# A change to a kernel

A Trainium2 kernel in raw Bass. Each change is traced through the code before it is run; then its result is given, and at the end why.

## The inputs

From the reference program:

~~~python
D_MODEL = 1024
BATCH = 1
SEQ = 128
DEPTH = 1
DEC_BATCH = 1
DEC_SEQ = 256
PAST_LEN = 128
GRID_W = 64
EPS = 1e-6
D_RNN = 1024
LRU_BLOCKS = 16
LRU_BLOCK = D_RNN // LRU_BLOCKS
CONV_WIDTH = 4
LRU_C = 8.0
N_HEADS = 8
Q_LORA = 384
KV_LORA = 256
NOPE_DIM = 64
ROPE_DIM = 32
QK_DIM = NOPE_DIM + ROPE_DIM
V_DIM = 64
ROPE_BASE = 10000.0
Q_BLOCK = 128
N_BRANCHES = 2
IN_WIDTH = 2 * D_RNN + Q_LORA + KV_LORA + ROPE_DIM + N_BRANCHES * D_MODEL
SPLITS = (D_RNN, 2 * D_RNN, 2 * D_RNN + Q_LORA, 2 * D_RNN + Q_LORA + KV_LORA, 2 * D_RNN + Q_LORA + KV_LORA + ROPE_DIM)
N_GROUPS = 4
EXPERTS_PER_GROUP = 4
N_EXPERTS = N_GROUPS * EXPERTS_PER_GROUP
TOP_K_IN_GROUP = 2
D_EXPERT = 512
kernel_name = 'hybrid_rglru_mla_hmoe_diffusion_step'
~~~

The reference program's inputs, by name, type and shape:

~~~text
x_prompt: float32 [1, 128, 1024]
x_sample: float32 [1, 256, 1024]
cache_mla_ckv: float32 [1, 1, 128, 256]
cache_mla_krope: float32 [1, 1, 128, 32]
state_rglru: float32 [1, 1, 2, 1024]
c: float32 [1, 1024]
c_ctx: float32 [1024]
norm1_g: float32 [1, 1024]
norm2_g: float32 [1, 1024]
w_mod: float32 [1, 1024, 6144]
b_mod: float32 [1, 6144]
w_in: float32 [1, 1024, 4768]
conv_w: float32 [1, 4, 1024]
conv_b: float32 [1, 1024]
lru_wa: float32 [1, 2, 16, 64, 64]
lru_ba: float32 [1, 2, 1024]
lru_wx: float32 [1, 2, 16, 64, 64]
lru_bx: float32 [1, 2, 1024]
lru_lam: float32 [1, 2, 1024]
q_a_norm: float32 [1, 384]
kv_a_norm: float32 [1, 256]
w_uq: float32 [1, 384, 768]
w_uk: float32 [1, 256, 512]
w_uv: float32 [1, 256, 512]
q_norm: float32 [1, 96]
k_norm: float32 [1, 96]
w_o_rnn: float32 [1, 1024, 1024]
w_o_mla: float32 [1, 512, 1024]
w_out: float32 [1, 1024, 1024]
router_wg: float32 [1, 1024, 4]
router_bg: float32 [1, 4]
router_we: float32 [1, 1024, 16]
router_be: float32 [1, 16]
exp_w1: float32 [1, 16, 1024, 512]
exp_w3: float32 [1, 16, 1024, 512]
exp_w2: float32 [1, 16, 512, 1024]
~~~

## The kernel

This version passes the check below. Parts that the changes do not touch are left out, as marked.

~~~python
from contextlib import ExitStack
import concourse.bass as bass
from concourse import mybir
ALU = mybir.AluOpType
ACT = mybir.ActivationFunctionType
AX = mybir.AxisListType
F32 = mybir.dt.float32
F32R = mybir.dt.float32r
I32 = mybir.dt.int32
P = 128
D = 1024
KT = D // P
CTX, LAT = 128, 256
NTOK = CTX + LAT
NT = NTOK // P
PADTOK = NTOK + 2
LAT0 = CTX + 2
H, NOPE, ROPE, QK, V = 8, 64, 32, 96, 64
QL, KVL = 384, 256
CK = KVL + ROPE
LRU_C = 8.0
EPS = 1e-6
NE, NG, EG, HID = 16, 4, 4, 512
NR = NG + NE
T = 96
ROUNDS = -(-NTOK // T)
CREDIT = 1
PAIRS = NE // 2
HB = HID // P
C_G, C_Q, C_KV, C_GATE = D, 2 * D, 2 * D + QL, 2 * D + QL + CK
BASE = 16512
PIECE = 2
PIECES = KT // PIECE
ALLP = 6 * PIECES
PRING = 4
SLOT = 4096
RING = 4
SEGS = ((0, 0, CTX), (1, CTX, NTOK))
PSEGS = ((0, CTX, 0), (CTX, NTOK, 2))
BMOD, N1, N2, CVEC, CONVW, CONVB, NVA = 0, 48, 56, 64, 80, 112, 120
BA, BX, LAM, STATE, NVB = 0, 16, 32, 48, 64
SH1, SC1, G1, SH2, SC2, G2 = (8 * i for i in range(6))
K_ID, K_UP, K_IOTA, K_ROPE, K_FIRST, K_THR, NK = 0, P, 2 * P, 2 * P + T, 2 * P + T + 64, 2 * P + T + 68, 2 * P + T + 68 + ROUNDS
SETS, BATCH = 8, 4
UNITS = [(h, q) for h in range(H) for q in range(NT)]
def stream_plan():
    plan = [("mod", c) for c in range(4)]
    plan += [("xrnn", 0), ("xrnn", 1), ("qlat", 0), ("kvlat", 0)]
    plan += [("mod", c) for c in range(4, 12)]
    plan += [("uq", 0), ("ukv", 0), ("grnn", 0), ("grnn", 1)]
    plan += [("gate", 0), ("gate", 1), ("ornn", 0), ("ornn", 1), ("gate", 2), ("gate", 3), ("omla", 0)]
    plan += [("wout", 0), ("wout", 1)]
    return plan
# ... lines 54 to 94 left out
def split_plan():
    spread = lambda name, groups: [((name, q), g) for q, g in enumerate(groups)]
    plan = spread("y", [("score", i) for i in (0, 2, 4, 6)]) + spread(("ornn", 0), [("score", i) for i in (9, 12, 15, 18)])
    plan += spread("hT", [("ornn", b) for b in range(4)]) + spread(("ornn", 1), [("ornn", b) for b in range(4)])
    plan += spread("yatt", [("ornn", b) for b in range(4, 8)]) + spread(("gate", 2), [("ornn", b) for b in range(4, 8)])
    plan += spread(("gate", 3), [("gate", b) for b in range(8, 12)]) + spread(("omla", 0), [("gate", b) for b in range(12, 16)])
    plan += spread(("wout", 0), [("omla", b) for b in range(3, 7)]) + spread(("wout", 1), [("mix", (1, 0))] * 4)
    return plan
MIX = [(0, 0), (1, 0), (0, 1), (1, 1), (2, 0), (2, 1)]
SPLIT_SLOTS = {("ornn", 0): (2, 3), ("ornn", 1): (0, 1), ("gate", 2): (2, 3), ("gate", 3): (0, 1),
               ("omla", 0): (2, 3), ("wout", 0): (0, 1), ("wout", 1): (2, 3)}
def hybrid_step(nc, io, y_prompt, y_sample, new_ckv, new_krope, new_state):
# ... lines 107 to 115 left out
    with ExitStack() as ctx:
        floats = 53200
        mem = nc.alloc_sbuf_tensor_at("mem", [P, floats], F32, offset=BASE)
        banks = [ctx.enter_context(nc.psum_tensor(f"bank{b}", [P, 512], F32)) for b in range(8)]
        def sem(name):
            return ctx.enter_context(nc.semaphore(name))
        top = [0]
        def take(n):
            at = top[0]
            top[0] += -(-n // 8) * 8
            assert top[0] <= floats, top[0]
            return at
        def view(at, *dims):
            n = 1
            for d in dims:
                n *= d
            ap = mem[:, at:at + n]
            if len(dims) == 2:
                ap = ap.rearrange("p (a b) -> p a b", a=dims[0])
            if len(dims) == 3:
                ap = ap.rearrange("p (a b c) -> p a b c", a=dims[0], b=dims[1])
            return ap
# ... lines 138 to 152 left out
        at_x = top[0]
        x = view(take(NT * D), NT, D)
        at_hT = take(KT * NTOK)
# ... lines 156 to 194 left out
        ident = const[:, K_ID:K_ID + P]
        upper = const[:, K_UP:K_UP + P]
        iota = const[:, K_IOTA:K_IOTA + T]
# ... lines 198 to 217 left out
        def small(*dims):
            n = 1
            for d in dims:
                n *= d
            at[0] += n
            assert at[0] <= tmp_at + H * QK
            return view(at[0] - n, *dims)
# ... lines 225 to 233 left out
        pcur, ccur = (small(2, NT) for _ in range(2))
# ... lines 235 to 237 left out
        late = ring_at[1:]
        def rounded(name, at, *dims):
            n = 1
            for d in dims:
                n *= d
            full = nc.alloc_sbuf_tensor_at(name, [P, n], F32R, offset=BASE + 4 * at)
            ap = full[:, :]
            if len(dims) == 2:
                ap = ap.rearrange("p (a b) -> p a b", a=dims[0])
            return ap
        ring_r = [[rounded(f"ring_r{b}_{q}", ring_at[b] + SLOT // 4 * q, SLOT // 4) for q in range(4)] for b in range(RING)]
        def blocks_r(name, at, blocks):
            return [rounded(f"{name}{q}", at + 2 * NTOK * q, 2, NTOK) for q in range(blocks // 2)]
# ... lines 251 to 259 left out
        def hi_by(name):
            return "pool" if name in ("y", ("ornn", 0)) else "act"
        def lo_by(name):
            return "pool" if name in SPLIT_SLOTS or name == "y" else "dve"
# ... lines 264 to 268 left out
        def split_parts(name, q):
            if name in SPLIT_SLOTS:
                lo_slot, hi_slot = SPLIT_SLOTS[name]
                return view(ring_at[lo_slot] + SLOT // 4 * q, SLOT // 4), ring_r[hi_slot][q], ring_r[lo_slot][q]
            whole, hi, lo = {"y": (y, y_hi, y_lo), "hT": (hT, hT_hi, hT_lo), "yatt": (yatt, yatt_hi, yatt_lo)}[name]
            if name == "yatt":
                return whole[:, q, :], hi[q // 2][:, q % 2, :], lo[q // 2][:, q % 2, :]
            return whole[:, 2 * q:2 * q + 2, :], hi[q], lo[q]
        ones_r, upper_r, sel = (rounded(n, a, *d) for n, a, d in zip(("ones_r", "upper_r", "sel"), exact_at, ((P,), (P,), (NT, NE))))
        def piece_of(p):
            j, q = p // PIECES, p % PIECES
            if j < 4:
                return view(raw_at[j % 3], KT, HID)[:, PIECE * q:PIECE * q + PIECE, :]
            hf, m2 = q // 2, q % 2
            return view(raw_at[j % 3], HB, D)[:, 2 * m2:2 * m2 + 2, 512 * hf:512 * hf + 512]
        w_hi = [rounded(f"w_hi{i}", late[0] + 1024 * i, PIECE, HID) for i in range(PRING)]
        w_lo = [rounded(f"w_lo{i}", late[1] + 1024 * i, PIECE, HID) for i in range(PRING)]
        xe_hi = [rounded(f"xe_hi{u}", late[2] + KT * T * u, KT, T) for u in range(2)]
        xe_lo = [rounded(f"xe_lo{u}", late[2] + KT * T * (2 + u), KT, T) for u in range(2)]
        assert KT * T * 4 <= SLOT
        h2_hi = rounded("h2_hi", at_y, NT, D)
        h2_lo = rounded("h2_lo", at_xc, NT, D)
        at = [0]
        def after(n, end):
            start = at[0]
            at[0] += -(-n // 8) * 8
            assert at[0] <= end
            return start
        at[0] = at_kl + NT * D
        he_hi = [rounded(f"he_hi{u}", after(HB * T, at_qln), HB, T) for u in range(2)]
        at[0] = late[2] + KT * T * 4
        he_lo = [rounded(f"he_lo{u}", after(HB * T, late[2] + SLOT), HB, T) for u in range(2)]
        at[0] = at_qln
        ye_hi = [rounded(f"ye_hi{u}", after(D, moe_end), D)[0:T] for u in range(2)]
        ye_lo = [rounded(f"ye_lo{u}", after(D, moe_end), D)[0:T] for u in range(2)]
        at[0] = extra_at + 2 * SLOT
        S = [rounded(f"S{u}", after(NT * T, at_x), NT, T) for u in range(2)]
        SWT = [rounded(f"ST{u}", after(NTOK, at_x), NTOK)[0:T] for u in range(2)]
        wcur = [rounded(f"wcur{u}", after(2 * NT, at_x), NT, 2) for u in range(2)]
        comb2 = rounded("comb2", after(2 * NT * (NE + 2), at_x), NT * (NE + 2), 2)
        comb2 = comb2.rearrange("p (t n) two -> p t n two", t=NT)
        wslot = [view(after(1, at_x), 1)[0:T] for u in range(2)]
        row = [view(a, D)[0:T] for a in (at_hT, at_hT + D)]
        hid = [view(a, HID)[0:T] for a in (at_hT + 2 * D, at_hT + 2 * D + HID)]
        def slot_of(key):
            return SPLIT_SLOTS[key][0] if key in SPLIT_SLOTS else chunk_no[key] % RING
        def chunk_ap(key):
            kind, _ = key
            at0 = ring_at[slot_of(key)]
            if kind in ("mod", "xrnn", "grnn", "gate", "ornn", "wout"):
                return view(at0, KT, 512)
            if kind == "qlat":
                return view(at0, KT, QL)
            if kind == "kvlat":
                return view(at0, KT, CK)
            if kind == "uq":
                return view(at0, 3, H * QK)
            if kind == "ukv":
                return view(at0, 4, 512)
            return view(at0, 4, D)
# ... lines 329 to 342 left out
        def slot_free(slot, n):
            before = [m for m in range(n) if slot in (slot_of(chunks[m]), SPLIT_SLOTS.get(chunks[m], (0, -1))[1])]
            return chunk_end[before[-1]] if before else None
        def loads(n):
            return sum(2 if k[0] == "ukv" else 1 for k in chunks[:n + 1] if slot_of(k) == slot_of(chunks[n]))
        def done(kind, which):
            return group_no[(kind, which)] + 1
        def out_of(kind, which):
            who, c = emptied_by[group_no[(kind, which)]]
            return freed[who], c
# ... lines 353 to 369 left out
        work_raw, work_sq, work_root, work_ready = (sem(n) for n in ("work_raw", "work_sq", "work_root", "work_ready"))
        qkT_ready, nmax_ready, exp_ready, prob_ready, pT_ready, yatt_ready = (sem(n) for n in (
            "qkT_ready", "nmax_ready", "exp_ready", "prob_ready", "pT_ready", "yatt_ready"))
        diag_ready, bc_ready, gate_ready, merged_ready, x_ready = (sem(n) for n in (
            "diag_ready", "bc_ready", "gate_ready", "merged_ready", "x_ready"))
        scale2_ready, h2T_low, h2T_high, sel_ready, exact_ready, route_exp = (sem(n) for n in (
            "scale2_ready", "h2T_low_ready", "h2T_high_ready", "sel_ready", "exact_ready", "route_exp"))
        final = sem("final")
        stored = sem("stored")
        e_loaded = [sem(f"{w}_loaded") for w in ("w1a", "w3a", "w1b", "w3b", "w2a", "w2b")]
        hi_ready, lo_ready, piece_used, xhi_ready, yhi_ready, h2hi_ready = (sem(n) for n in (
            "hi_ready", "lo_ready", "piece_used", "xhi_ready", "yhi_ready", "h2hi_ready"))
        S_ready, gathered, xe_ready, sil_ready, he_ready = (sem(n) for n in (
            "S_ready", "gathered", "xe_ready", "sil_ready", "he_ready"))
        g_out, t_done, h_done, ht_out = (sem(n) for n in ("rows_ready", "rows_turned", "hidden_turned", "heT_ready"))
        swt_done = [sem(f"map_turned{u}") for u in range(2)]
        ye_ready, sc_done, swt_ready, pos_cur, acc_step, pos_round = (sem(n) for n in (
            "ye_ready", "scattered", "swt_ready", "pos_cur", "acc_step", "pos_round"))
        hehi_ready = sem("hehi_ready")
        block = ctx.enter_context(nc.Block())
        @block.sync
        def _(sp):
            w_in = io["w_in"][0].rearrange("(f p) n -> p f n", p=P)
            w_mod = io["w_mod"][0].rearrange("(f p) n -> p f n", p=P)
            o_rnn = io["w_o_rnn"][0].rearrange("(f p) n -> p f n", p=P)
            w_out = io["w_out"][0].rearrange("(f p) n -> p f n", p=P)
            for n, (kind, c) in enumerate(chunks):
                slot = slot_of((kind, c))
                if slot_free(slot, n) is not None:
# ... lines 399 to 421 left out
            def expert_chunk(j, e):
                dst = raw_at[j % 3]
                if j < 4:
                    src = (io["exp_w1"] if j % 2 == 0 else io["exp_w3"])[0, bass.ds(e + j // 2, 1)]
                    sp.dma_start(view(dst, KT, HID), src.rearrange("e (f p) n -> p (e f) n", p=P)).then_inc(e_loaded[j], 16)
                else:
                    src = io["exp_w2"][0, bass.ds(e + j - 4, 1)]
                    sp.dma_start(view(dst, HB, D), src.rearrange("e (f p) n -> p (e f) n", p=P)).then_inc(e_loaded[j], 16)
            def expert_pair(k, e):
                for j in range(6):
                    sp.wait_ge(lo_ready, ALLP * k + PIECES * (j - 2))
                    expert_chunk(j, e)
# ... lines 434 to 449 left out
        def _(pool):
# ... lines 451 to 462 left out
            def spread(dst, name, n):
                src = io[name][0].rearrange("(a n) -> a n", a=1)
                pool.dma_start(dst, src.to_broadcast([P, n])).then_inc(row_in, 16)
# ... lines 466 to 473 left out
            for n in split_order:
# ... lines 475 to 485 left out
                pool.wait_ge(hi_made[hi_by(name)], hi_count[(name, q)])
                pool.tensor_tensor(lo, whole, hi.bitcast(F32), ALU.subtract).then_inc(lo_made["pool"], 1)
            pool.wait_ge(filled, done("mix", (NT - 1, 1)))
            pool.memset(acc, 0.0).then_inc(acc_step, 1)
        @block.scalar
        def _(act):
            steps = [0]
            def chain(ins):
                steps[0] += 1
                ins.then_inc(act_chain, 1)
                act.wait_ge(act_chain, steps[0])
            def full(kind, which):
                act.wait_ge(filled, done(kind, which))
            act.dma_start(const, io["consts"]).then_inc(const_in, 16)
            va_row, vb_row = mem[0:NVA, at_qln:at_qln + P], mem[0:NVB, at_qln + P:at_qln + 2 * P]
            def rows(dst, lo, ap):
                src = ap.rearrange("(r n) -> r n", n=P)
                act.dma_start(dst[lo:lo + src.shape[0], :], src).then_inc(vec_in, 16)
# ... lines 504 to 527 left out
            for n, (kind, which, who) in enumerate(plan):
                b = banks[n % 8]
                for m in beside[(kind, which)]:
# ... lines 531 to 539 left out
                    else:
                        act.wait_ge(*out_of("pv", len(UNITS) - 1))
                    act.activation(hi, whole, ACT.Copy).then_inc(hi_made["act"], 1)
                if who == "act":
                    act.wait_ge(filled, n + 1)
                if kind == "mod":
                    if which >= 2:
                        act.wait_ge(filled, done("modT", which - 2))
                    act.activation(mrow[which % 2], b[0:2, :], ACT.Copy).then_inc(freed["act"], 1)
                if kind == "xrnn":
                    j = which
                    if j >= 2:
                        act.wait_ge(conv_done, j - 1)
                    act.activation(xpad[j % 2][:, 1:1 + CTX], b[:, 0:CTX], ACT.Copy).then_inc(xpad_ready, 1)
                    act.activation(xpad[j % 2][:, 1 + LAT0:1 + PADTOK], b[:, CTX:NTOK], ACT.Copy).then_inc(freed["act"], 1)
                elif kind in ("qlat", "kvlat"):
                    act.wait_ge(filled, n + 1)
# ... lines 557 to 581 left out
                elif kind == "qlT":
                    act.activation(qlT[:, which, :], b[:, 0:NTOK], ACT.Copy).then_inc(freed["act"], 1)
                elif kind == "ckvT":
                    act.activation(ckvT[:, which, :], b[:, :], ACT.Copy).then_inc(freed["act"], 1)
                elif kind == "uq":
                    t, hf = which
# ... lines 588 to 591 left out
                    act.activation(work[:, t % 2, 4 * hf:4 * hf + 4, :], b[:, 0:4 * QK].rearrange("p (h d) -> p h d", d=QK),
                                   ACT.Copy).then_inc(freed["act"], 1)
                elif kind == "uk":
                    w = which + 3
                    act.wait_ge(filled, done("qkT", (w - 2, 1)))
                    act.activation(work[:, w % 2, :, 0:NOPE], b[:, :].rearrange("p (h d) -> p h d", d=NOPE),
                                   ACT.Copy).then_inc(freed["act"], 1)
                elif kind == "uv":
                    act.activation(values[:, which, :], b[:, :], ACT.Copy).then_inc(freed["act"], 1)
                if (kind == "uq" and which[1] == 1) or kind == "uk":
                    w = which[0] if kind == "uq" else which + 3
                    act.wait_ge(work_sq, w + 1)
                    act.activation(rsh[:, w, :], ssh[:, w, :], ACT.Sqrt, scale=1.0 / QK, bias=eps).then_inc(work_root, 1)
                elif kind == "qkT":
                    w, hf = which
                    src = b[0:QK, :].rearrange("p (h n) -> p h n", n=P)
                    dst = qT[0:QK, 4 * hf:4 * hf + 4, w * P:(w + 1) * P] if w < 3 else \
                        kT[0:QK, 4 * hf:4 * hf + 4, (w - 3) * P:(w - 2) * P]
                    act.activation(dst, src, ACT.Copy).then_inc(freed["act"], 1)
                elif kind == "grnn":
                    if which >= 2:
# ... lines 613 to 624 left out
                elif kind == "pT":
                    i = which
                    nk = CTX if UNITS[i][1] == 0 else NTOK
                    if i >= 2:
                        act.wait_ge(filled, done("pv", i - 2))
                    act.activation(pT[:, i % 2, 0:nk], b[:, 0:nk], ACT.Copy).then_inc(freed["act"], 1)
                elif kind in ("gb1", "gb2"):
                    c, hf = which
# ... lines 633 to 643 left out
                elif kind == "state":
                    act.activation(st_row[0:16, :], b[0:16, 0:P], ACT.Copy).then_inc(freed["act"], 1)
                    act.wait_ge(freed["act"], emptied_by[n][1])
                    act.dma_start(new_state[0, 0].rearrange("d (j p) -> (d j) p", p=P), st_row[0:16, :]).then_inc(stored, 16)
# ... lines 648 to 654 left out
                elif kind == "h2tok":
                    t, hf = which
                    act.wait_ge(filled, n + 1)
                    act.activation(h2_hi[:, t, 512 * hf:512 * hf + 512], b[:, :], ACT.Copy).then_inc(h2hi_ready, 1)
                    if which == (NT - 1, 1):
                        act.wait_ge(sel_ready, 1)
                        chain(act.activation(gsh, gsh, ACT.Exp))
                        act.activation(e21, e21, ACT.Exp).then_inc(route_exp, 1)
                elif kind == "omla":
                    act.wait_ge(merged_raw, which + 1)
                    act.activation(merged_hi[which // 2][:, which % 2, :], merged[:, which, :], ACT.Copy).then_inc(merged_hi_ready, 1)
                elif kind == "mix" and which[1] == 1:
                    t = which[0]
# ... lines 668 to 681 left out
            with act.Fori(0, rounds) as r:
                with act.Fori(0, PAIRS) as i:
                    k = r * PAIRS + i
                    def split_hi(first, end):
                        for p in range(first, end):
                            if p % PIECES == 0:
                                act.wait_ge(e_loaded[p // PIECES], 16 * k + 16)
                            act.wait_ge(piece_used, ALLP * k + p + 1)
                            act.activation(w_hi[p % PRING], piece_of(p), ACT.Copy).then_inc(hi_ready, 1)
                    def silu(u):
                        act.wait_ge(piece_used, ALLP * k + 8 * u + 4 + PRING)
                        act.wait_ge(h_done, 2 * k + CREDIT)
                        act.activation(hid[u], banks[4 + 2 * u][0:T, :], ACT.Silu).then_inc(sil_ready, 1)
                    def hidden_hi(u):
                        act.wait_ge(h_done, 2 * k + u + 1 + CREDIT)
                        act.activation(he_hi[u], banks[4 + 2 * u][:, 0:HB * T].rearrange("p (f t) -> p f t", t=T), ACT.Copy).then_inc(hehi_ready, 1)
                    def output_hi(u, hf):
                        act.wait_ge(sc_done, 6 * k + CREDIT)
                        act.wait_ge(swt_ready, 4 * k + 2 * u + 2)
                        act.wait_ge(piece_used, ALLP * k + 16 + 4 * u + 2 * hf + 2 + PRING)
                        act.activation(ye_hi[u][:, 512 * hf:512 * hf + 512], banks[2 * u + hf][0:T, :], ACT.Copy, scale=wslot[u])\
                           .then_inc(yhi_ready, 1)
                    split_hi(0, 4)
                    for u in range(2):
                        act.wait_ge(t_done, 4 * k + 2 * u + CREDIT)
                        for hf in range(2):
                            act.wait_ge(gathered, 4 * k + 2 * u + hf + 1)
                            act.activation(row[u][:, 512 * hf:512 * hf + 512], banks[2 * u + hf][0:T, :], ACT.Copy).then_inc(g_out, 1)
                    for u in range(2):
                        for hf in range(2):
                            act.wait_ge(t_done, 4 * k + 2 * u + hf + 1 + CREDIT)
                            act.activation(xe_hi[u][:, 4 * hf:4 * hf + 4, :], banks[2 * u + hf][:, 0:4 * T].rearrange("p (f t) -> p f t", t=T),
                                           ACT.Copy).then_inc(xhi_ready, 1)
                    split_hi(4, 8)
                    silu(0)
                    split_hi(8, 16)
                    hidden_hi(0)
                    silu(1)
                    split_hi(16, 22)
                    hidden_hi(1)
                    output_hi(0, 0)
                    split_hi(22, 24)
                    output_hi(0, 1)
                    output_hi(1, 0)
                    output_hi(1, 1)
# ... lines 727 to 732 left out
        def _(dve):
            steps = [0]
            def chain(ins):
                steps[0] += 1
                ins.then_inc(dve_chain, 1)
                dve.wait_ge(dve_chain, steps[0])
            def tt(out, a, b, op, **kw):
                return dve.tensor_tensor(out, a, b, op, **kw)
            def ts(out, a, s1, op0, s2=None, op1=None):
                if op1 is None:
                    return dve.tensor_scalar(out, a, s1, None, op0)
                return dve.tensor_scalar(out, a, s1, s2, op0, op1)
            def stt(out, a, s, b, op0, op1):
                return dve.scalar_tensor_tensor(out=out, in0=a, scalar=s, in1=b, op0=op0, op1=op1)
            def norm_x(col, n_root, tiles):
                dve.wait_ge(root, n_root)
                cols = slice(col + tiles[0], col + tiles[-1] + 1)
                chain(dve.reciprocal(rs[:, cols], rs[:, cols]))
                for t in tiles:
                    ts(xs[:, t, :], x[:, t, :], rs[:, col + t:col + t + 1], ALU.mult).then_inc(xs_ready, 1)
            def softplus_cols():
                dve.wait_ge(lru_exp, 1)
# ... lines 755 to 767 left out
                chain(ts(nhc, acc16, LRU_C / 2, ALU.mult))
                ts(hc, acc16, -LRU_C / 2, ALU.mult).then_inc(lru_cols, 1)
            def lru_finish(m):
                d, j = m % 2, m // 2
# ... lines 772 to 792 left out
            def head_norm(w):
# ... lines 794 to 799 left out
                chain(tt(sq, cur, cur, ALU.mult))
                dve.tensor_reduce(ssh[:, w, :], sq, AX.X, ALU.add).then_inc(work_sq, 1)
                dve.wait_ge(work_root, w + 1)
                chain(dve.reciprocal(rsh[:, w, :], rsh[:, w, :]))
# ... lines 804 to 816 left out
                last.then_inc(work_ready, 1)
            def diag(row, c, hf):
                at4 = mcol[:, row + 4 * hf:row + 4 * hf + 4, c:c + 1]
                tt(diagonal[hf], ident[:, None, :].to_broadcast([P, 4, P]), at4.to_broadcast([P, 4, P]), ALU.mult).then_inc(diag_ready, 1)
            def first_max(one, v, m):
                chain(tt(one, v, m.to_broadcast([P, NT, 4]), ALU.is_equal))
                chain(tt(one, one, const[:, None, K_FIRST:K_FIRST + 4].to_broadcast([P, NT, 4]), ALU.mult))
                chain(dve.tensor_reduce(gz, one, AX.X, ALU.max))
                chain(tt(one, one, gz.to_broadcast([P, NT, 4]), ALU.is_equal))
            def route():
# ... lines 827 to 838 left out
                first_max(o2, t4, m2)
                tt(e21, m2, m1, ALU.subtract).then_inc(sel_ready, 1)
                dve.wait_ge(route_exp, 1)
                chain(dve.tensor_reduce(gz, gsh, AX.X, ALU.add))
# ... lines 843 to 864 left out
            for n, (kind, which, who) in enumerate(plan):
                b = banks[n % 8]
                for m in beside[(kind, which)]:
                    piece = splits[m][0]
                    if lo_by(piece[0]) == "dve":
                        whole, hi, lo = split_parts(*piece)
                        dve.wait_ge(hi_made["act"], hi_count[piece])
                        tt(lo, whole, hi.bitcast(F32), ALU.subtract).then_inc(lo_made["dve"], 1)
                if kind == "mix" and which in ((1, 1), (2, 0)):
                    norm_x(9, 8 + which[0] - 1, [which[0] - 1])
                if who == "dve":
                    dve.wait_ge(filled, n + 1)
                if kind == "vec":
                    if which == 0:
                        dve.tensor_copy(va, b[:, 0:NVA]).then_inc(freed["dve"], 1)
                    else:
                        dve.tensor_copy(vb, b[:, 0:NVB]).then_inc(freed["dve"], 1)
                        dve.wait_ge(freed["dve"], 2)
                        ts(lam[:, 5, :], vb[:, LAM:LAM + 16], -1.0, ALU.mult).then_inc(cols_ready, 1)
                        dve.wait_ge(cols_ready, 1)
                        tt(lam[:, 0, :], vb[:, LAM:LAM + 16], lam[:, 5, :], ALU.max).then_inc(lru_ez, 1)
                        dve.wait_ge(tanhc_ready, 1)
                        chain(stt(tanh_c, tanh_c, 1.0, va[:, CVEC:CVEC + 2 * KT].rearrange("p (a b) -> p a b", a=2), ALU.add, ALU.mult))
                        ts(silu_c.rearrange("p f c -> p c f"), tanh_c, 0.5, ALU.mult).then_inc(silu_ready, 1)
                        dve.wait_ge(x_in, 32)
                        norm_x(0, 1, range(NT))
# ... lines 891 to 961 left out
                elif kind == "score":
# ... lines 963 to 965 left out
                    chain(dve.tensor_reduce(rmax[:, i:i + 1], b[:, 0:nk], AX.X, ALU.max))
                    ts(rmax[:, i:i + 1], rmax[:, i:i + 1], -QK ** -0.5, ALU.mult).then_inc(nmax_ready, 1)
                    dve.wait_ge(freed["act"], emptied_by[n][1])
                    chain(dve.reciprocal(rsum[:, i:i + 1], rsum[:, i:i + 1]))
                    ts(prob[:, i % 3, 0:nk], prob[:, i % 3, 0:nk], rsum[:, i:i + 1], ALU.mult).then_inc(prob_ready, 1)
                elif kind == "pv":
                    h, q = UNITS[which]
# ... lines 973 to 992 left out
                elif kind == "mix":
# ... lines 994 to 998 left out
                    if place >= 2:
                        dve.wait_ge(x_ready, place - 1)
                    tt(scratch[place % 2], b[:, :], bc[:, min(t, 1), seg], ALU.mult).then_inc(freed["dve"], 1)
                    dve.wait_ge(freed["dve"], emptied_by[n][1])
                    tt(x[:, t, seg], x[:, t, seg], scratch[place % 2], ALU.add).then_inc(x_ready, 1)
                    if which in ((0, 0), (1, 1)):
                        for half in range(2):
# ... lines 1006 to 1023 left out
                elif kind == "h2tok":
                    t, hf = which
                    seg = slice(512 * hf, 512 * hf + 512)
                    dve.wait_ge(h2hi_ready, 2 * t + hf + 1)
                    tt(h2_lo[:, t, seg], b[:, :], h2_hi[:, t, seg].bitcast(F32), ALU.subtract).then_inc(freed["dve"], 1)
                elif kind == "pos":
                    cnt = b[:, 64:64 + NE]
# ... lines 1031 to 1033 left out
                    chain(ts(posm, posm, -1.0, ALU.add))
                    chain(ts(rcount, const[:, K_THR:K_THR + ROUNDS], cmax, ALU.is_lt))
                    chain(dve.tensor_reduce(nrf, rcount, AX.X, ALU.add))
                    dve.tensor_copy(nri, nrf).then_inc(freed["dve"], 1)
                    dve.wait_ge(freed["dve"], emptied_by[n][1])
            rounds = dve.value_load(nri[0:1, :], min_val=1, max_val=ROUNDS)
            def maps(k, col, before):
                for u in range(2):
                    dve.wait_ge(swt_done[u], k + CREDIT)
                    dve.tensor_copy(pcur[:, u, :], posm[:, :, bass.ds(col + u, 1)].rearrange("p t e -> p (t e)")).then_inc(pos_cur, 1)
                    dve.tensor_copy(wcur[u], comb2[:, :, bass.ds(col + u, 1), :].rearrange("p t e two -> p (t e) two")).then_inc(pos_cur, 1)
                    dve.wait_ge(pos_cur, 4 * before + 2 * u + 2)
                    for t in range(NT):
                        ts(S[u][:, t, :], iota, pcur[:, u, t:t + 1], ALU.is_equal).then_inc(S_ready, 1)
            with dve.Fori(0, rounds) as r:
                maps(r * PAIRS, 0, r * (PAIRS + 1))
                with dve.Fori(0, PAIRS) as i:
                    k = r * PAIRS + i
                    def split_lo(first, end):
                        for p in range(first, end):
                            dve.wait_ge(hi_ready, ALLP * k + p + 1)
                            tt(w_lo[p % PRING], piece_of(p), w_hi[p % PRING].bitcast(F32), ALU.subtract).then_inc(lo_ready, 1)
                    def hidden(u):
                        dve.wait_ge(sil_ready, 2 * k + u + 1)
                        dve.wait_ge(piece_used, ALLP * k + 8 * u + 8 + PRING)
                        tt(hid[u], hid[u], banks[5 + 2 * u][0:T, :], ALU.mult).then_inc(he_ready, 1)
                    def hidden_lo(u):
                        dve.wait_ge(hehi_ready, 2 * k + u + 1)
                        tt(he_lo[u], banks[4 + 2 * u][:, 0:HB * T].rearrange("p (f t) -> p f t", t=T), he_hi[u].bitcast(F32),
                           ALU.subtract).then_inc(ht_out, 1)
                    split_lo(0, 4)
                    for u in range(2):
                        dve.wait_ge(sc_done, 6 * k + CREDIT)
                        dve.wait_ge(swt_done[u], k + 1 + CREDIT)
                        dve.tensor_copy(SWT[u], banks[6 + u][0:T, 0:NTOK]).then_inc(swt_ready, 1)
                        dve.wait_ge(yhi_ready, 4 * k + CREDIT)
                        dve.wait_ge(ye_ready, 4 * k + CREDIT)
                        dve.tensor_reduce(wslot[u], banks[6 + u][0:T, NTOK:NTOK + 2], AX.X, ALU.add).then_inc(swt_ready, 1)
                    for u in range(2):
                        for hf in range(2):
                            seg = slice(4 * hf, 4 * hf + 4)
                            dve.wait_ge(xhi_ready, 4 * k + 2 * u + hf + 1)
                            tt(xe_lo[u][:, seg, :], banks[2 * u + hf][:, 0:4 * T].rearrange("p (f t) -> p f t", t=T),
                               xe_hi[u][:, seg, :].bitcast(F32), ALU.subtract).then_inc(xe_ready, 1)
                    split_lo(4, 11)
                    hidden(0)
                    split_lo(11, 16)
                    hidden_lo(0)
                    split_lo(16, 19)
                    hidden(1)
                    split_lo(19, 22)
                    hidden_lo(1)
                    split_lo(22, 24)
                    maps(k + 1, 2 * i + 2, k + r + 1)
                    for u in range(2):
                        for hf in range(2):
                            seg = slice(512 * hf, 512 * hf + 512)
                            dve.wait_ge(yhi_ready, 4 * k + 2 * u + hf + 1 + CREDIT)
                            stt(ye_lo[u][:, seg], banks[2 * u + hf][0:T, :], wslot[u], ye_hi[u][:, seg].bitcast(F32), ALU.mult, ALU.subtract)\
                                .then_inc(ye_ready, 1)
                    dve.wait_ge(acc_step, 6 * k + 1)
                    for m in range(6):
                        hf, t = m // 3, m % 3
                        dve.wait_ge(sc_done, 6 * k + m + 1 + CREDIT)
                        part = acc[:, t, 512 * hf:512 * hf + 512]
                        tt(part, part, banks[4 + m % 4][:, :], ALU.add).then_inc(acc_step, 1)
                dve.wait_ge(S_ready, (r + 1) * (PAIRS + 1) * 6)
                dve.tensor_scalar(posm, posm, -float(T), None, ALU.add).then_inc(pos_round, 1)
                dve.wait_ge(pos_round, r + 1)
            dve.wait_ge(acc_step, rounds * (6 * PAIRS) + 1)
            for t in range(NT):
                chain(tt(acc[:, t, :], acc[:, t, :], bc[:, min(t, 1), :], ALU.mult))
                tt(x[:, t, :], x[:, t, :], acc[:, t, :], ALU.add).then_inc(final, 1)
        @block.tensor
        def _(pe):
            va_row, vb_row = mem[0:NVA, at_qln:at_qln + P], mem[0:NVB, at_qln + P:at_qln + 2 * P]
            def weights(key):
                pe.wait_ge(loaded[slot_of(key)], 16 * loads(chunk_no[key]))
                return chunk_ap(key)
            def split_weights(key, f, col, width):
                lo_slot, hi_slot = SPLIT_SLOTS[key]
                at_col = f * (D if key[0] == "omla" else 512) + col
                q, lo = at_col // (SLOT // 4), at_col % (SLOT // 4)
                return [ring_r[b][q][:, lo:lo + width] for b in (hi_slot, lo_slot)]
            def split_product(out, left, right, first, last):
                pe.matmul(out, left[0], right[0], start=first, stop=False)
                pe.matmul(out, left[0], right[1], start=False, stop=False)
                return pe.matmul(out, left[1], right[0], start=False, stop=last)
# ... lines 1122 to 1259 left out
                elif kind == "pos":
                    pe.wait_ge(exact_ready, 2)
                    pe.wait_ge(sel_ready, 2)
                    for t in range(NT):
                        for t2 in range(t + 1):
                            pe.matmul(b[:, NE * t:NE * t + NE], upper_r if t2 == t else ones_r, sel[:, t2, :],
                                      start=(t2 == 0), stop=(t2 == t))
                    for t2 in range(NT):
                        mm = pe.matmul(b[:, 64:64 + NE], ones_r, sel[:, t2, :], start=(t2 == 0), stop=(t2 == NT - 1))
                mm.then_inc(filled, 1)
            for w in ("act", "dve"):
                pe.wait_ge(freed[w], count[w])
            for s in [*swt_done, sc_done, h_done, t_done]:
                pe.sem_inc(s, CREDIT)
            pe.sem_inc(piece_used, PRING)
            pe.wait_ge(*out_of("pos", 0))
            rounds = pe.value_load(nri[0:1, :], min_val=1, max_val=ROUNDS)
            with pe.Fori(0, rounds) as r:
                with pe.Fori(0, PAIRS) as i:
                    k = r * PAIRS + i
                    pe.wait_ge(ye_ready, 4 * k + CREDIT)
                    for u in range(2):
                        pe.wait_ge(S_ready, 6 * (k + r) + 3 * u + 3)
                        for hf in range(2):
                            seg = slice(512 * hf, 512 * hf + 512)
                            for t in range(NT):
                                pe.matmul(banks[2 * u + hf][0:T, :], S[u][:, t, :], h2_hi[:, t, seg], start=(t == 0), stop=False)
                                mm = pe.matmul(banks[2 * u + hf][0:T, :], S[u][:, t, :], h2_lo[:, t, seg], start=False, stop=(t == NT - 1))
                            mm.then_inc(gathered, 1)
                    pe.wait_ge(acc_step, 6 * k + 1)
                    for u in range(2):
                        for t in range(NT):
                            pe.transpose(banks[6 + u][0:T, t * P:t * P + P], S[u][:, t, :].bitcast(F32), ident)
                        for t in range(NT):
                            mm = pe.matmul(banks[6 + u][0:T, NTOK:NTOK + 2], S[u][:, t, :], wcur[u][:, t, :], start=(t == 0), stop=(t == NT - 1))
                        mm.then_inc(swt_done[u], 1)
                    for u in range(2):
                        for hf in range(2):
                            pe.wait_ge(g_out, 4 * k + 2 * u + hf + 1)
                            for f in range(4):
                                mm = pe.transpose(banks[2 * u + hf][:, T * f:T * f + T], row[u][:, (4 * hf + f) * P:(4 * hf + f + 1) * P],
                                                  ident[0:T, 0:T])
                            mm.then_inc(t_done, 1)
                    def products(p, left_hi, left_lo):
                        pe.wait_ge(lo_ready, ALLP * k + p + 1)
                        j, q = p // PIECES, p % PIECES
                        out, blocks = (banks[4 + j], KT) if j < 4 else (banks[2 * (j - 4) + q // 2], HB)
                        out = out[0:T, :]
                        for z in range(PIECE):
                            f = (PIECE * q + z) % blocks
                            hi, lo = w_hi[p % PRING][:, z, :], w_lo[p % PRING][:, z, :]
                            pe.matmul(out, left_hi[:, f, :], hi, start=(f == 0), stop=False)
                            pe.matmul(out, left_hi[:, f, :], lo, start=False, stop=False)
                            mm = pe.matmul(out, left_lo[:, f, :], hi, start=False, stop=(f == blocks - 1))
                        mm.then_inc(piece_used, 1)
                    def turn_hidden(u):
                        pe.wait_ge(he_ready, 2 * k + u + 1)
                        for f in range(HB):
                            mm = pe.transpose(banks[4 + 2 * u][:, T * f:T * f + T], hid[u][:, f * P:f * P + P], ident[0:T, 0:T])
                        mm.then_inc(h_done, 1)
                    pe.wait_ge(xe_ready, 4 * k + 2)
                    for p in range(8):
                        products(p, xe_hi[0], xe_lo[0])
                    pe.wait_ge(xe_ready, 4 * k + 4)
                    pe.wait_ge(swt_ready, 4 * k + 4)
                    for p in range(8, 12):
                        products(p, xe_hi[1], xe_lo[1])
                    turn_hidden(0)
                    for p in range(12, 16):
                        products(p, xe_hi[1], xe_lo[1])
                    pe.wait_ge(ht_out, 2 * k + 1)
                    for p in range(16, 18):
                        products(p, he_hi[0], he_lo[0])
                    turn_hidden(1)
                    for p in range(18, 20):
                        products(p, he_hi[0], he_lo[0])
                    pe.wait_ge(ht_out, 2 * k + 2)
                    for p in range(20, 24):
                        products(p, he_hi[1], he_lo[1])
                    def scatter(m, u):
                        hf, t = m // 3, m % 3
                        seg = slice(512 * hf, 512 * hf + 512)
                        pe.matmul(banks[4 + m % 4][:, :], SWT[u][:, t * P:t * P + P], ye_hi[u][:, seg], start=(u == 0), stop=False)
                        return pe.matmul(banks[4 + m % 4][:, :], SWT[u][:, t * P:t * P + P], ye_lo[u][:, seg], start=False, stop=(u == 1))
                    pe.wait_ge(ye_ready, 4 * k + 2 + CREDIT)
                    for m in range(4):
                        scatter(m, 0)
                    pe.wait_ge(ye_ready, 4 * k + 3 + CREDIT)
                    for m in range(6):
                        if m == 3:
                            pe.wait_ge(ye_ready, 4 * k + 4 + CREDIT)
                        if m >= 4:
                            pe.wait_ge(acc_step, 6 * k + m - 2)
                            scatter(m, 0)
                        scatter(m, 1).then_inc(sc_done, 1)
_NAMES = ['x_prompt', 'x_sample', 'cache_mla_ckv', 'cache_mla_krope', 'state_rglru', 'c', 'c_ctx', 'norm1_g', 'norm2_g',
          'w_mod', 'b_mod', 'w_in', 'conv_w', 'conv_b', 'lru_wa', 'lru_ba', 'lru_wx', 'lru_bx', 'lru_lam', 'q_a_norm',
          'kv_a_norm', 'w_uq', 'w_uk', 'w_uv', 'q_norm', 'k_norm', 'w_o_rnn', 'w_o_mla', 'w_out', 'router_wg', 'router_bg',
          'router_we', 'router_be', 'exp_w1', 'exp_w3', 'exp_w2']
_OUTS = [(1, CTX, D), (1, LAT, D), (1, 1, CTX, KVL), (1, 1, CTX, ROPE), (1, 1, 2, D)]
# ... lines 1360 to 1374 left out
def kernel(**inputs):
# ... lines 1376 to 1384 left out
    for key, a in arrays.items():
        io[key[3:]] = nc.dram_tensor(key, a.shape, _mybir.dt.from_np(a.dtype), kind="ExternalInput").ap()
    outs = [nc.dram_tensor(f"out_{i}", s, _mybir.dt.float32, kind="ExternalOutput").ap() for i, s in enumerate(_OUTS)]
# ... lines 1388 to 1391 left out
~~~

## The check

Each version is built for the chip and then run in the instruction-level simulator with its race detector on. The run must end, and the outputs must be finite and agree with the reference within bounds. A version can fail by a data race, a semaphore race, a deadlock, NaN or inf, wrong values, a read of memory that it has not written, or a refusal by the build. The simulator fills memory that was never written with NaN and refuses most reads of bytes that still belong to an earlier tile.

## Change 1, to the kernel above

~~~diff
--- before.py
+++ after.py
@@ -283,8 +283,8 @@
             return view(raw_at[j % 3], HB, D)[:, 2 * m2:2 * m2 + 2, 512 * hf:512 * hf + 512]
         w_hi = [rounded(f"w_hi{i}", late[0] + 1024 * i, PIECE, HID) for i in range(PRING)]
         w_lo = [rounded(f"w_lo{i}", late[1] + 1024 * i, PIECE, HID) for i in range(PRING)]
-        xe_hi = [rounded(f"xe_hi{u}", late[2] + KT * T * u, KT, T) for u in range(2)]
-        xe_lo = [rounded(f"xe_lo{u}", late[2] + KT * T * (2 + u), KT, T) for u in range(2)]
+        xe_hi = rounded("xe_hi", late[2], KT, 2 * T)
+        xe_lo = rounded("xe_lo", late[2] + KT * T * 2, KT, 2 * T)
         assert KT * T * 4 <= SLOT
         h2_hi = rounded("h2_hi", at_y, NT, D)
         h2_lo = rounded("h2_lo", at_xc, NT, D)
@@ -302,14 +302,13 @@
         ye_hi = [rounded(f"ye_hi{u}", after(D, moe_end), D)[0:T] for u in range(2)]
         ye_lo = [rounded(f"ye_lo{u}", after(D, moe_end), D)[0:T] for u in range(2)]
         at[0] = extra_at + 2 * SLOT
-        S = [rounded(f"S{u}", after(NT * T, at_x), NT, T) for u in range(2)]
+        S = rounded("S", after(2 * NT * T, at_x), NT, 2 * T)
         SWT = [rounded(f"ST{u}", after(NTOK, at_x), NTOK)[0:T] for u in range(2)]
         wcur = [rounded(f"wcur{u}", after(2 * NT, at_x), NT, 2) for u in range(2)]
         comb2 = rounded("comb2", after(2 * NT * (NE + 2), at_x), NT * (NE + 2), 2)
         comb2 = comb2.rearrange("p (t n) two -> p t n two", t=NT)
         wslot = [view(after(1, at_x), 1)[0:T] for u in range(2)]
-        row = [view(a, D)[0:T] for a in (at_hT, at_hT + D)]
-        hid = [view(a, HID)[0:T] for a in (at_hT + 2 * D, at_hT + 2 * D + HID)]
+        hid = [view(a, HID)[0:T] for a in (at_hT, at_hT + HID)]
         def slot_of(key):
             return SPLIT_SLOTS[key][0] if key in SPLIT_SLOTS else chunk_no[key] % RING
         def chunk_ap(key):
@@ -381,7 +380,7 @@
             "hi_ready", "lo_ready", "piece_used", "xhi_ready", "yhi_ready", "h2hi_ready"))
         S_ready, gathered, xe_ready, sil_ready, he_ready = (sem(n) for n in (
             "S_ready", "gathered", "xe_ready", "sil_ready", "he_ready"))
-        g_out, t_done, h_done, ht_out = (sem(n) for n in ("rows_ready", "rows_turned", "hidden_turned", "heT_ready"))
+        h_done, ht_out = sem("hidden_turned"), sem("heT_ready")
         swt_done = [sem(f"map_turned{u}") for u in range(2)]
         ye_ready, sc_done, swt_ready, pos_cur, acc_step, pos_round = (sem(n) for n in (
             "ye_ready", "scattered", "swt_ready", "pos_cur", "acc_step", "pos_round"))
@@ -702,16 +701,9 @@
                         act.activation(ye_hi[u][:, 512 * hf:512 * hf + 512], banks[2 * u + hf][0:T, :], ACT.Copy, scale=wslot[u])\
                            .then_inc(yhi_ready, 1)
                     split_hi(0, 4)
-                    for u in range(2):
-                        act.wait_ge(t_done, 4 * k + 2 * u + CREDIT)
-                        for hf in range(2):
-                            act.wait_ge(gathered, 4 * k + 2 * u + hf + 1)
-                            act.activation(row[u][:, 512 * hf:512 * hf + 512], banks[2 * u + hf][0:T, :], ACT.Copy).then_inc(g_out, 1)
-                    for u in range(2):
-                        for hf in range(2):
-                            act.wait_ge(t_done, 4 * k + 2 * u + hf + 1 + CREDIT)
-                            act.activation(xe_hi[u][:, 4 * hf:4 * hf + 4, :], banks[2 * u + hf][:, 0:4 * T].rearrange("p (f t) -> p f t", t=T),
-                                           ACT.Copy).then_inc(xhi_ready, 1)
+                    for f in range(KT):
+                        act.wait_ge(gathered, KT * k + f + 1)
+                        act.activation(xe_hi[:, f, :], banks[f][:, 0:2 * T], ACT.Copy).then_inc(xhi_ready, 1)
                     split_hi(4, 8)
                     silu(0)
                     split_hi(8, 16)
@@ -1044,7 +1036,7 @@
                     dve.tensor_copy(wcur[u], comb2[:, :, bass.ds(col + u, 1), :].rearrange("p t e two -> p (t e) two")).then_inc(pos_cur, 1)
                     dve.wait_ge(pos_cur, 4 * before + 2 * u + 2)
                     for t in range(NT):
-                        ts(S[u][:, t, :], iota, pcur[:, u, t:t + 1], ALU.is_equal).then_inc(S_ready, 1)
+                        ts(S[:, t, T * u:T * u + T], iota, pcur[:, u, t:t + 1], ALU.is_equal).then_inc(S_ready, 1)
             with dve.Fori(0, rounds) as r:
                 maps(r * PAIRS, 0, r * (PAIRS + 1))
                 with dve.Fori(0, PAIRS) as i:
@@ -1062,19 +1054,16 @@
                         tt(he_lo[u], banks[4 + 2 * u][:, 0:HB * T].rearrange("p (f t) -> p f t", t=T), he_hi[u].bitcast(F32),
                            ALU.subtract).then_inc(ht_out, 1)
                     split_lo(0, 4)
+                    for f in range(KT):
+                        dve.wait_ge(gathered, KT * k + f + 1)
+                        dve.tensor_copy(xe_lo[:, f, :], banks[f][:, 2 * T:4 * T]).then_inc(xe_ready, 1)
                     for u in range(2):
                         dve.wait_ge(sc_done, 6 * k + CREDIT)
                         dve.wait_ge(swt_done[u], k + 1 + CREDIT)
-                        dve.tensor_copy(SWT[u], banks[6 + u][0:T, 0:NTOK]).then_inc(swt_ready, 1)
+                        dve.tensor_copy(SWT[u], banks[u][0:T, 0:NTOK]).then_inc(swt_ready, 1)
                         dve.wait_ge(yhi_ready, 4 * k + CREDIT)
                         dve.wait_ge(ye_ready, 4 * k + CREDIT)
-                        dve.tensor_reduce(wslot[u], banks[6 + u][0:T, NTOK:NTOK + 2], AX.X, ALU.add).then_inc(swt_ready, 1)
-                    for u in range(2):
-                        for hf in range(2):
-                            seg = slice(4 * hf, 4 * hf + 4)
-                            dve.wait_ge(xhi_ready, 4 * k + 2 * u + hf + 1)
-                            tt(xe_lo[u][:, seg, :], banks[2 * u + hf][:, 0:4 * T].rearrange("p (f t) -> p f t", t=T),
-                               xe_hi[u][:, seg, :].bitcast(F32), ALU.subtract).then_inc(xe_ready, 1)
+                        dve.tensor_reduce(wslot[u], banks[u][0:T, NTOK:NTOK + 2], AX.X, ALU.add).then_inc(swt_ready, 1)
                     split_lo(4, 11)
                     hidden(0)
                     split_lo(11, 16)
@@ -1269,7 +1258,7 @@
                 mm.then_inc(filled, 1)
             for w in ("act", "dve"):
                 pe.wait_ge(freed[w], count[w])
-            for s in [*swt_done, sc_done, h_done, t_done]:
+            for s in [*swt_done, sc_done, h_done]:
                 pe.sem_inc(s, CREDIT)
             pe.sem_inc(piece_used, PRING)
             pe.wait_ge(*out_of("pos", 0))
@@ -1278,28 +1267,23 @@
                 with pe.Fori(0, PAIRS) as i:
                     k = r * PAIRS + i
                     pe.wait_ge(ye_ready, 4 * k + CREDIT)
-                    for u in range(2):
-                        pe.wait_ge(S_ready, 6 * (k + r) + 3 * u + 3)
-                        for hf in range(2):
-                            seg = slice(512 * hf, 512 * hf + 512)
+                    pe.wait_ge(S_ready, 6 * (k + r) + 6)
+                    for f in range(KT):
+                        if f == 4:
+                            pe.wait_ge(acc_step, 6 * k + 1)
+                        for z, part in enumerate((h2_hi, h2_lo)):
                             for t in range(NT):
-                                pe.matmul(banks[2 * u + hf][0:T, :], S[u][:, t, :], h2_hi[:, t, seg], start=(t == 0), stop=False)
-                                mm = pe.matmul(banks[2 * u + hf][0:T, :], S[u][:, t, :], h2_lo[:, t, seg], start=False, stop=(t == NT - 1))
-                            mm.then_inc(gathered, 1)
-                    pe.wait_ge(acc_step, 6 * k + 1)
+                                mm = pe.matmul(banks[f][:, 2 * T * z:2 * T * (z + 1)], part[:, t, f * P:f * P + P], S[:, t, :],
+                                               start=(t == 0), stop=(t == NT - 1))
+                        mm.then_inc(gathered, 1)
+                    pe.wait_ge(xhi_ready, KT * k + 2)
+                    pe.wait_ge(xe_ready, KT * k + 2)
                     for u in range(2):
                         for t in range(NT):
-                            pe.transpose(banks[6 + u][0:T, t * P:t * P + P], S[u][:, t, :].bitcast(F32), ident)
+                            pe.transpose(banks[u][0:T, t * P:t * P + P], S[:, t, T * u:T * u + T].bitcast(F32), ident)
                         for t in range(NT):
-                            mm = pe.matmul(banks[6 + u][0:T, NTOK:NTOK + 2], S[u][:, t, :], wcur[u][:, t, :], start=(t == 0), stop=(t == NT - 1))
+                            mm = pe.matmul(banks[u][0:T, NTOK:NTOK + 2], S[:, t, T * u:T * u + T], wcur[u][:, t, :], start=(t == 0), stop=(t == NT - 1))
                         mm.then_inc(swt_done[u], 1)
-                    for u in range(2):
-                        for hf in range(2):
-                            pe.wait_ge(g_out, 4 * k + 2 * u + hf + 1)
-                            for f in range(4):
-                                mm = pe.transpose(banks[2 * u + hf][:, T * f:T * f + T], row[u][:, (4 * hf + f) * P:(4 * hf + f + 1) * P],
-                                                  ident[0:T, 0:T])
-                            mm.then_inc(t_done, 1)
                     def products(p, left_hi, left_lo):
                         pe.wait_ge(lo_ready, ALLP * k + p + 1)
                         j, q = p // PIECES, p % PIECES
@@ -1317,16 +1301,15 @@
                         for f in range(HB):
                             mm = pe.transpose(banks[4 + 2 * u][:, T * f:T * f + T], hid[u][:, f * P:f * P + P], ident[0:T, 0:T])
                         mm.then_inc(h_done, 1)
-                    pe.wait_ge(xe_ready, 4 * k + 2)
-                    for p in range(8):
-                        products(p, xe_hi[0], xe_lo[0])
-                    pe.wait_ge(xe_ready, 4 * k + 4)
-                    pe.wait_ge(swt_ready, 4 * k + 4)
-                    for p in range(8, 12):
-                        products(p, xe_hi[1], xe_lo[1])
+                    pe.wait_ge(xhi_ready, KT * k + KT)
+                    pe.wait_ge(xe_ready, KT * k + KT)
+                    tokens = [(xe_hi[:, :, T * u:T * u + T], xe_lo[:, :, T * u:T * u + T]) for u in range(2)]
+                    for p in range(12):
+                        products(p, *tokens[p // 8])
                     turn_hidden(0)
                     for p in range(12, 16):
-                        products(p, xe_hi[1], xe_lo[1])
+                        products(p, *tokens[1])
+                    pe.wait_ge(swt_ready, 4 * k + 4)
                     pe.wait_ge(ht_out, 2 * k + 1)
                     for p in range(16, 18):
                         products(p, he_hi[0], he_lo[0])
~~~

### Trace

**Step 1. The diff, hunk by hunk.**
- Hunk 1: `xe_hi` and `xe_lo` become single [KT, 2T] = [8, 192] float32r tensors at `late[2]` and `late[2] + 1536`.
- Hunk 2: `S` becomes one [NT, 192] tensor; `row` is removed; `hid` moves to `at_hT`, `at_hT + HID`.
- Hunk 3: semaphores `g_out` and `t_done` are removed.
- Hunk 4: ScalarE copies `banks[f][:, 0:2*T]` into `xe_hi[:, f, :]` for f = 0..7, waiting on `gathered`, incrementing `xhi_ready`.
- Hunk 5: `maps` writes `S[:, t, T*u:T*u+T]`.
- Hunk 6: VectorE copies `banks[f][:, 2*T:4*T]` into `xe_lo[:, f, :]`, waiting on `gathered`, incrementing `xe_ready`; `SWT` and `wslot` now read `banks[u]`; the old subtraction is removed.
- Hunk 7: the credit on `t_done` is removed.
- Hunk 8: the gather writes banks 0..7, hi part in columns 0:192, lo part in 192:384; the map transposes move to banks 0 and 1; the row transposes are removed.
- Hunk 9: new waits before `products`; `swt_ready` is waited for later, before p = 16.

**Step 2. Space and aliases.** `xe_hi` takes 8 × 192 = 1536 floats, `xe_lo` the next 1536, ending at 3072 = `KT * T * 4`, where `he_lo` begins as before. `S` takes 2 × 3 × 96 = 576 floats, the sum of the two old tensors of 288, so `SWT` and what follows keep their addresses. `hid` now lies where `row` lay. `row[0]` was first written by ScalarE after `gathered`; `hid[0]` is first written by `silu(0)` on the same engine after `piece_used >= 8`, later in the TensorE stream, so earlier users of `at_hT` are finished.

**Step 3. Gather matmuls: shapes and flags.** The stationary operand `part[:, t, f*P:f*P+P]` is [128 tokens, 128 features], the moving operand `S[:, t, :]` is [128 tokens, 192], the output [128, 192] fp32 within one bank. Both operands are `rounded` tensors. In each bank the group z = 0 runs t = 0, 1, 2 to its end before z = 1 starts. Does the second `start=True` damage the first group? The Trainium skill, PSUM — Partial Sum Buffer, states that a first matmul clears the written-bits of the bank and leaves the data, so columns 0:192 keep the finished sums and nothing accumulates there again.

**Step 4. Values.** `S` holds ones and zeros, with at most one token per column, so columns 0:192 hold selected `h2_hi` values and columns 192:384 selected `h2_lo` values, features on partitions. That is the layout `products` uses as `left_hi[:, f, :]`, sliced to 96 columns per expert by `tokens`. For p = 0..7 `tokens[0]` goes to banks 4, 5; for p = 8..15 `tokens[1]` goes to banks 6, 7, matching the old assignment.

**Step 5. Writes into the banks by the gather.** Banks 0..3 were last read by `output_hi` and the `ye_lo` instructions of trip k−1. `ye_lo` waits for `yhi_ready >= 4k + 2u + hf + 1 + CREDIT`, and no printed line credits `yhi_ready` or `ye_ready`; without a credit the last wait of trip 0 would need 5 from four increments. The passing code therefore gives that credit in lines left out, which are not guessed at; with it, `pe.wait_ge(ye_ready, 4 * k + CREDIT)` covers all four at k = 0 (1), k = 3 (13) and k = 7 (29). Banks 4..7 were last read by the accumulation; `pe.wait_ge(acc_step, 6 * k + 1)` at f == 4 needs 1, 19, 43: the memset plus six additions per earlier trip. Both groups of banks are free when written.

**Step 6. The two new readers of `banks[f]`.** TensorE increments `gathered` once per bank, after the lo group: values 8k+1 .. 8k+8. ScalarE runs
`act.wait_ge(gathered, KT * k + f + 1)` then reads `banks[f][:, 0:2 * T]`.
VectorE runs
`dve.wait_ge(gathered, KT * k + f + 1)` then reads `banks[f][:, 2 * T:4 * T]`.
At k = 0, f = 0 both wait for the value 1; at k = 3, f = 4 both for 29; at k = 7, f = 7 both for 64. Does anything order the ScalarE read of bank f against the VectorE read of bank f? The removed VectorE block held `dve.wait_ge(xhi_ready, 4 * k + 2 * u + hf + 1)`, which put its read after the ScalarE read of the same bank; the new loop has no wait on `xhi_ready`. The waits ahead of it, in `split_lo(0, 4)`, need `hi_ready >= 24k + 4`, raised by `split_hi(0, 4)`, which precedes the ScalarE bank copies and so says nothing about them. In the other direction ScalarE waits only on `e_loaded`, `piece_used` and `gathered`, never on `xe_ready`. Both reads cover all 128 partitions, hence all four quadrants. The Trainium skill, PSUM — Partial Sum Buffer, states that two different engines on one bank and quadrant at once collide, a ScalarE read with a VectorE read included, even at disjoint columns, and that guarding goes by bank and not by address. The pair is unordered on every bank of every trip, first on bank 0 at k = 0: a PSUM bank conflict.

**Step 7. Map transposes into banks 0 and 1.** `pe.wait_ge(xhi_ready, KT * k + 2)` and `pe.wait_ge(xe_ready, KT * k + 2)` need 2 at k = 0 and 58 at k = 7, the copies of f = 0 and f = 1 on both engines, so the overwrite follows them. VectorE reads `banks[u]` after `swt_done[u] >= k + 1 + CREDIT`. The next write to bank 0 is p = 16, behind `pe.wait_ge(swt_ready, 4 * k + 4)`. `maps(k + 1, ...)` rewrites its half of `S` after the same `swt_done[u]` value, which comes from a matmul issued after the gather; the Trainium skill, TensorE: Matmul & The Clock Gate, states that matmuls complete in program order.

**Step 8. Reuse of `xe_hi`, `xe_lo` and banks 4..7.** The copies of trip k+1 wait on `gathered >= 8(k+1) + 1`, raised after all `products` of trip k. Product p = 0 writes bank 4 behind `xhi_ready` and `xe_ready >= 8k + 8`, after all sixteen copies.

**Step 9. Progress and counts.** ScalarE's copies need `piece_used >= 24k + 4` (the credit `PRING` gives 4 at k = 0) and `gathered`; VectorE's need `hi_ready` and `gathered`; neither depends on TensorE work beyond the gather. `S_ready >= 6(k + r) + 6` equals the old wait for u = 1. Each new wait is met by increments from a single engine's stream, and no cycle forms.

**Step 10. Weighing.** Shapes, space, flags and counts close. The one open fault is the unordered pair of step 6, present in the code on every schedule from the first expert pair on. The race detector should stop the run on a bank conflict between the ScalarE read of `banks[0][:, 0:192]` and the VectorE read of `banks[0][:, 192:384]`, or on a later bank of that loop. A pass would need a detector that ignores two readers at disjoint columns.

Verdict before the run: it fails with a data race (chance of passing: 17 in 100).

### Result

The version failed with a data race.

~~~text
PsumBankConflict: PSUM bank conflict (core 0): DVE READ(bank0) and the earlier Activation READ(bank0) both use PSUM bank 0, partitions 0-31, and nothing orders them: the earlier instruction is Activation instruction #335 and engine DVE is only synchronized with Activation instructions through #334.
Prior Instruction I-1250 : ACT Activation wait:S[gathered]>=R[Activation_tmp_1247] out=[dt.float32r@xe_hi_105_set:[[1536, 128], [1, 192]]] in=[dt.float32@bank0_set:[[512, 128], [1, 192]], 0, 1, 0] func=ActivationFunctionType.Copy  update:S[xhi_ready]++1
Current Instruction I-2714 : DVE TensorCopy wait:S[gathered]>=R[DVE_tmp_2711] out=[dt.float32r@xe_lo_106_set:[[1536, 128], [1, 192]]] in=[dt.float32@bank0_set+192:[[512, 128], [1, 192]]]  update:S[xe_ready]++1
~~~

## Trying a fix

Step 6 found it: Activation #335 is the f = 0 copy into `xe_hi`; DVE I-2714 reads columns 192:384 of `bank0` for `xe_lo`, ordered only through #334. Both wait on `gathered`. A repair can make one bank reader wait for the other; `xhi_ready` already counts ScalarE's copies.

~~~diff
--- before.py
+++ after.py
@@ -1056,5 +1056,5 @@
                     split_lo(0, 4)
                     for f in range(KT):
-                        dve.wait_ge(gathered, KT * k + f + 1)
+                        dve.wait_ge(xhi_ready, KT * k + f + 1)
                         dve.tensor_copy(xe_lo[:, f, :], banks[f][:, 2 * T:4 * T]).then_inc(xe_ready, 1)
                     for u in range(2):
~~~

Increment 8k + f + 1 of `xhi_ready` follows ScalarE's read of bank f, which itself waited for `gathered`, so the gather's writes stay ordered before VectorE too. The copies on ScalarE never wait for `xe_ready`, so no cycle forms, and no count or space changes. What remains is a fault the conflict hid, in `hid` at its new address or in the moved map transposes; both appear ordered. Chance of passing: 88 in 100.

The patched version passed the check.

The run confirms the cause, and none of the checked faults was left behind it; the patched version was not run on a chip. The patch cures the fault: VectorE's copy from a bank now follows ScalarE's. It keeps the whole change and gives up only the overlap of the two reads within one bank, since ScalarE may be reading bank f + 1 while VectorE reads bank f. The reverse order, with ScalarE waiting on `xe_ready`, is another place to mend.

## Why change 1 failed

The rule is in the message and in the Trainium skill, PSUM — Partial Sum Buffer, which agree: two engines on one bank and quadrant at once collide, read against read included, at disjoint columns too. By that page a chip raises the collision error and readers mostly get wrong data where the reads overlap in time (not run). Before the change, `dve.wait_ge(xhi_ready, 4 * k + 2 * u + hf + 1)` protected these reads.

The trace in hindsight. Step 6 decided it, and its values 1, 29 and 64 recount correctly. Step 5 rested on left-out lines for the credit on `yhi_ready` and `ye_ready`; step 2 did likewise for the earlier users of `at_hT`. The message settles the doubt of step 10: the detector counts two readers at disjoint columns as a conflict. The trace named no second fault, and the run of the patched version showed none. That version keeps the two groups per bank of step 3 and passed in the simulator.

To carry over. When a change lets ScalarE and VectorE empty different columns of one PSUM bank after the same TensorE semaphore, check that some chain of waits puts one read after the other, or that reads which can overlap in time use different banks or different quadrants, and list the waits that left with the removed block.
